# A change to a kernel

A Trainium2 kernel in raw Bass. Each change is traced through the code before it is run; then its result is given, and at the end why.

## The inputs

From the reference program:

~~~python
D_MODEL = 1024
BATCH = 1
SEQ = 512
DEPTH = 1
HEAD_DIM = 64
DSA_HEADS = 8
DIFF_HEADS = 4
DIFF_DIM = 64
IDX_HEADS = 8
IDX_DIM = 64
TOPK_MAX = 256
D_FF = 4 * D_MODEL
ROPE_THETA = 10000.0
EPS = 1e-6
Q_BLOCK = 128
NEG = -1e30
DSA_W = DSA_HEADS * HEAD_DIM
DIFF_W = DIFF_HEADS * 2 * DIFF_DIM
MIX_W = DSA_W + DIFF_W
IN_SIZES = (DSA_W, DSA_W, DSA_W,
            IDX_HEADS * IDX_DIM, IDX_DIM, IDX_HEADS,
            DIFF_W, DIFF_W, DIFF_W)
IN_COLS = int(sum(IN_SIZES))
SPLIT_POINTS = tuple(int(v) for v in np.cumsum(IN_SIZES)[:-1])
f32 = jnp.float32
N_HEADS_ATTN = 8
N_KV_HEADS = 2
HEAD_DIM_ATTN = 64
ATTN_GROUP = N_HEADS_ATTN // N_KV_HEADS
WINDOW = 128
ATTN_BLOCK = WINDOW
N_REL_BUCKETS = 32
REL_MAX_DISTANCE = 128
N_HEADS_MLSTM = 4
HEAD_DIM_MLSTM = 128
MLSTM_CHUNK = 64
CONV_WIDTH = 5
ATTN_Q_W = N_HEADS_ATTN * HEAD_DIM_ATTN
ATTN_KV_W = N_KV_HEADS * HEAD_DIM_ATTN
MLSTM_W = N_HEADS_MLSTM * HEAD_DIM_MLSTM
MLSTM_GATE_W = 2 * 2 * N_HEADS_MLSTM
def setup_inputs(seed=0):
    out = dict(first_inputs(seed))
    for name, value in second_inputs(seed + 1).items():
        if name != "x":
            out[name + "_2"] = value
    return out
def setup_inputs(seed=0):
    import zlib
    import numpy as np
    out = dict(_drawn_inputs(seed))
    spreads = {}
    factors = {'g_post_mix': 2.721,
     'g_pre_mlp': 2.857,
     'g_post_mlp': 2.903,
     'lambda_q1': 8.0,
     'norm1_g_2': 8.0,
     'attn_q_gain_2': 8.0,
     'attn_k_gain_2': 8.0,
     'attn_sink_2': 8.0,
     'rel_bias_table_2': 2.926,
     'mlstm_conv_b_2': 64.0,
     'mlstm_out_gain_2': 8.0,
     'merge_b_2': 8.0,
     'norm2_g_2': 4.714,
     'b_router_group_2': 5.27,
     'b_router_expert_2': 7.163}
    for name, (base, spread) in spreads.items():
        noise = np.random.default_rng([zlib.crc32(name.encode()), seed]).standard_normal(out[name].shape)
        drawn = base * np.exp(spread * noise) if base else spread * noise
        out[name] = __import__('jax').numpy.asarray(drawn.astype(out[name].dtype))
    for name, factor in factors.items():
        out[name] = (out[name] * factor).astype(out[name].dtype)
    return out
~~~

## The kernel

This version passes the check below. Parts that the changes do not touch are left out, as marked.

~~~python
import math
from contextlib import ExitStack
import numpy as np
import concourse.bass as bass
from concourse import mybir
F32 = mybir.dt.float32
I32 = mybir.dt.int32
ALU = mybir.AluOpType
ACT = mybir.ActivationFunctionType
AX = mybir.AxisListType
P = 128
D = 1024
SEQ = 512
NT = SEQ // P
KT = D // P
HD = 64
# ... lines 17 to 26 left out
DM = 128
MROWS = 36
# ... lines 29 to 36 left out
QA2, KVA2, QM, KM, VM, OM, GM, MG = 0, 512, 768, 1280, 1792, 2304, 2816, 2832
def build(nc, io, out):
    ctx = ExitStack()
    with ctx:
        def sb(name, shape, dt=F32):
            return ctx.enter_context(nc.sbuf_tensor(name, shape, dt))
        def sem(name):
            return ctx.enter_context(nc.semaphore(name))
        ps = ctx.enter_context(nc.psum_tensor("ps", [P, 8, 512], F32))
        W = sb("W", [P, 6 * 4096])
        ring = [W[:, s * 4096:(s + 1) * 4096] for s in range(2)]
        R = W[:, 2 * 4096:]
        expert_w = [[W[:, (3 * s + j) * 4096:(3 * s + j + 1) * 4096] for j in range(3)] for s in (1, 0)]
        x = sb("x", [P, NT, D])
        hT = sb("hT", [P, KT, SEQ])
        mix = sb("mix", [P, NT, D])
        yT = sb("yT", [P, KT, SEQ])
        cbuf = sb("cbuf", [P, 8 * 516])
        stage = sb("stage", [P, 2, D])
        smb = sb("smb", [P, 4, 512])
        ptb = sb("ptb", [P, 2, 512])
# ... lines 58 to 74 left out
        hss, hstd, hrs = col(32), col(32), col(32)
# ... lines 76 to 104 left out
        qkT = R[:, 0:4096].rearrange("p (c t) -> p c t", c=8)
        vext = R[:, 4096:6160].rearrange("p (i h e) -> p i h e", i=NT, h=4)
        sigT = R[:, 6160:8208].rearrange("p (c t) -> p c t", c=4)
        bias = R[:, 8208:11280].rearrange("p (h t) -> p h t", h=8)
        qT = R[:, 11280:13328].rearrange("p (c t) -> p c t", c=4)
        kdup = R[:, 13328:14352].rearrange("p (g t) -> p g t", g=2)
        va2 = R[:, 14352:14864].rearrange("p (i c) -> p i c", i=NT)
        E = R[:, 8208:12304].rearrange("p (s j t) -> p s j t", s=2, j=NT)
# ... lines 113 to 119 stand in the diff
        lfw = gw[2].rearrange("p (q i c) -> p q i c", q=3, i=NT)
        rows = yT[0:MROWS, 0:4, :]
        one_row = yT[0:MROWS, 4, :]
        zero_row = yT[0:MROWS, 5, :]
        selr = yT[0:MROWS, 6:8, :].rearrange("p a (r m) -> p (a r) m", m=P)
        onehot = smb[0:NE, 1, :]
        wmask = smb[0:8, 2, :]
        bline = smb[0:8, 3, :]
# ... lines 128 to 139 left out
        mergeb = sb("mergeb", [P, 16])
# ... lines 141 to 197 left out
        w1, w2 = io["w_in"][0], io["w_in_2"][0]
        def cols_of(w, a, n):
            return w[:, a:a + n].rearrange("(k p) c -> p k c", p=P)
# ... lines 201 to 205 left out
        C_DOWN = C_UP + 8
# ... lines 207 to 209 left out
        C_MERGE = C_P2 + len(chunks2)
        C_WO2 = C_MERGE + 6
        def ring_view(c, k, n):
            return ring[c % 2][:, 0:k * n].rearrange("p (k n) -> p k n", k=k)
# ... lines 214 to 223 left out
        ring_load = [sem(f"ring_load{s}") for s in range(2)]
        branch_load, gates_load = sem("branch_load"), sem("gates_load")
        up_prod, up_kept, up_read, u_out = sem("up_prod"), sem("up_kept"), sem("up_read"), sem("u_out")
        w_sums, t_sums = sem("w_sums"), sem("t_sums")
# ... lines 228 to 232 left out
        proj_done = sem("proj_done")
# ... lines 234 to 239 left out
        probT_done, pt_ready, pv_done = sem("probT_done"), sem("pt_ready"), sem("pv_done")
        o_sq, o_ss, o_std, o_evac = sem("o_sq"), sem("o_ss"), sem("o_std"), sem("o_evac")
        y_done, x_ready = sem("y_done"), sem("x_ready")
# ... lines 243 to 252 left out
        grow_done, grow_evac, scan_done, gcol_done, acol_ready, em_ready = (
            sem("grow_done"), sem("grow_evac"), sem("scan_done"), sem("gcol_done"), sem("acol_ready"),
            sem("em_ready"))
# ... lines 256 to 263 stand in the diff
            sem("sel_ready"), sem("rank_done"), sem("slots_ready"), sem("y_zero"))
        wr_load, masks_ready = sem("wr_load"), sem("masks_ready")
        fetches = sem("fetches")
# ... lines 267 to 277 left out
        y_gather = [[sem(f"y_gather{c}_{i}") for i in range(NT)] for c in range(2)]
        add_done, out_store = sem("add_done"), sem("out_store")
        G1 = [("rope", 0, c, qiT[:, c, :]) for c in range(4)]
# ... lines 281 to 290 left out
        G2 = [("vm", b, i) for i in range(NT)]
# ... lines 292 to 294 left out
        BESIDE = len(G2)
# ... lines 296 to 305 left out
        units = []
# ... lines 307 to 325 left out
        for n in range(NT):
            lo, hi = max(0, n - 1), min(NT, n + 2)
# ... lines 328 to 347 left out
        PAIRS = [(units[u], units[u + 1]) for u in range(N_UNITS1, len(units), 2)]
        def beside(a):
            n, last = len(G2) - BESIDE, len(PAIRS) + 1
            return range(BESIDE + n * min(a, last) // last, BESIDE + n * min(a + 1, last) // last)
        MAPS = m
        chunk_done = {}
        for g, it_ in enumerate(G1 + G2):
            chunk_done[it_[1]] = (proj_done, g + 1)
# ... lines 356 to 363 stand in the diff
        UP_ORDER += [(c, name) for c in range(2) for name in PRODUCTS[2:]]
        UP_ORDER += [(c, name) for c in range(2, 8) for name in PRODUCTS]
        DOWN_ORDER = [(n, name) for n in range(6) for name in PRODUCTS]
        DOWN_ORDER += [(n, name) for n in (6, 7) for name in PRODUCTS[:5]]
        DOWN_ORDER += [(n, name) for name in PRODUCTS[5:] for n in (6, 7)]
# ... lines 369 to 376 left out
        for q in range(8):
            chunk_done[C_UP + q] = (up_prod, up_count(q, "P4"))
            chunk_done[C_DOWN + q] = (down_prod, down_count(q, "P4" if q != 6 else "P3"))
        READ_BY = dict(P2=1, P6=2, P3=4, P7=5, P5=6, P4=7)
        def up_bank(c, name):
            return (4 + 7 * c + PRODUCTS.index(name)) % 8
        def up_bank_free(c, name):
            p = PRODUCTS.index(name)
            if p == 0:
                return up_read, 7 * (c - 1)
# ... lines 387 to 392 stand in the diff
        def turn_bank(n, i, half):
            if n == T_MLP and i == NT - 1:
                return half
# ... lines 396 to 398 left out
        def _(sp):
            for i in range(NT):
                sp.dma_start(x[:, i, :], io["x"][0, i * P:(i + 1) * P, :]).then_inc(x_load[i], 16)
            def load(c, src):
                if c >= 2:
                    sp.wait_ge(*chunk_done[c - 2])
                k, n = src.shape[1], src.shape[2]
                dst = kv_view(c) if c == C_GATES else ring_view(c, k, n)
                sp.dma_start(dst, src).then_inc(ring_load[c % 2], 16)
# ... lines 408 to 410 left out
            for name, pattern in VECS:
                src = io[name][0].rearrange(pattern, p=P)
                sp.dma_start(vec_rows[row:row + src.shape[0], :], src).then_inc(gain_load, 16)
# ... lines 414 to 420 left out
            def small_in(dst, src):
                smalls.append(dst)
                sp.dma_start(dst, src, allow_slow_non_contiguous=True).then_inc(small_load, 16)
# ... lines 424 to 436 left out
            sp.dma_start(onehot, io["bucket_onehot"]).then_inc(onehot_load, 16)
            sp.dma_start(wmask, io["window_mask"]).then_inc(onehot_load, 16)
            for c in range(2, C_UP):
                load(c, chunks[c])
            for n in range(2):
                sp.wait_ge(y_done, n + 1)
                sp.dma_start(up_view(n), up_cols(slice(n * 512, (n + 1) * 512))).then_inc(ring_load[n], 16)
            for n in range(2, 8):
                if n < 4:
                    sp.wait_ge(ring_load[n % 2], 16 * ((C_UP + n) // 2))
                sp.wait_ge(*chunk_done[C_WO + n - 2 if n < 4 else C_UP + n - 2])
                sp.dma_start(up_view(n), up_cols(slice(n * 512, (n + 1) * 512))).then_inc(ring_load[n % 2], 16)
            for n in range(8):
                half, q = n // 4, n % 4
                load(C_DOWN + n, io["w_down"][0][q * 1024:(q + 1) * 1024, half * 512:(half + 1) * 512]
                     .rearrange("(k p) c -> p k c", p=P))
            sp.wait_ge(w_sums, 32 + 4 * 7)
            for n, src in enumerate(chunks2):
                load(C_P2 + n, src)
# ... lines 456 to 465 stand in the diff
                                 io[name][0][:, half * 512:(half + 1) * 512].rearrange("(k p) c -> p k c", p=P)
                                 ).then_inc(sm, 16)
            for half in range(2):
                load(C_WO2 + half, cols_of(io["w_out_2"][0], 512 * half, 512))
            names = ("w_expert_gate_2", "w_expert_up_2", "w_expert_down_2")
            views = [[expert_w[s][j].rearrange("p (k n) -> p k n", k=k) for j, k in enumerate((8, 8, 4))] for s in range(2)]
            source = [io[nm_].rearrange("l e (p k) n -> (l e) p k n", p=P) for nm_ in names[:2]]
            source += [io[names[2]].rearrange("l e (k p) n -> (l e) p k n", p=P)]
# ... lines 474 to 479 stand in the diff
            for j in (2, first, 1 - first):
                sp.wait_ge(*(slot_free[j] if j < 2 else (u_done, 8)))
                if j == 1 - first:
                    sp.wait_ge(turn_evac, 48)
                sp.dma_start(views[1][j], source[j][1]).then_inc(loads[j][1], 16)
            with sp.Fori(0, NE // 2 - 1) as it:
                for s in range(2):
                    e = it * 2 + (2 + s)
                    for j, used in enumerate((ex["gub"], ex["gub"], ex["downb"])):
                        sp.wait_ge(used, it * 2 + (s + 1))
                        sp.dma_start(views[s][j], source[j][e]).then_inc(loads[j][s], 16)
            sp.wait_ge(job_ready, 1)
            sp.wait_ge(ex["downb"], NE)
            n = sp.value_load(njobs[0:1, 0:1], min_val=0, max_val=MAXJOBS)
            with sp.If(n > 0):
                with sp.Fori(0, n) as j:
                    which = sp.value_load(jobs[0:1, bass.ds(j, 1)], min_val=0, max_val=NE - 1)
                    sp.wait_ge(ov["free"], j + 1)
                    for q, nm_ in enumerate(("wg", "wu", "wd")):
                        sp.dma_start(views[0][q], source[q][which]).then_inc(ov[nm_], 16)
            for i in range(NT):
                sp.wait_ge(add_done, NT + i + 1)
                sp.dma_start(out[0, i * P:(i + 1) * P, :], x[:, i, :]).then_inc(out_store, 16)
            sp.wait_ge(out_store, 16 * NT)
        @block.gpsimd
        def _(pool):
            step = [0]
            def then(ins):
                step[0] += 1
                ins.then_inc(zero_ready, 1)
                pool.wait_ge(zero_ready, step[0])
            for t, v in ((ident, 0.0), (cmask, 0.0), (fmask, 0.0), (ones, 0.0)):
                then(pool.memset(t[:, :], v))
            then(pool.affine_select(out=ident[:, :], in_=ident[:, :], compare_op=ALU.not_equal, fill=1.0,
                                    base=0, pattern=[[-1, P]], channel_multiplier=1))
            then(pool.affine_select(out=cmask[:, 384:512], in_=cmask[:, 384:512], compare_op=ALU.is_ge, fill=NEG,
                                    base=0, pattern=[[-1, P]], channel_multiplier=1))
            then(pool.affine_select(out=fmask[:, :], in_=fmask[:, :], compare_op=ALU.is_ge, fill=NEG,
                                    base=0, pattern=[[1, P]], channel_multiplier=-1))
# ... lines 519 to 536 left out
            pool.dma_start(bias, skew).then_inc(bias_load, 16)
            then(pool.memset(yT[0:MROWS, :, :], 0.0))
            then(pool.memset(one_row, 1.0))
            for dr in range(2):
                then(pool.affine_select(out=selr[:, 4 * dr:4 * dr + 4, :], in_=selr[:, 4 * dr:4 * dr + 4, :],
# ... lines 542 to 552 stand in the diff
            pool.affine_select(out=ltri, in_=ltri, compare_op=ALU.is_ge, fill=1.0,
                               base=0, pattern=[[-1, P]], channel_multiplier=1).then_inc(masks_ready, 1)
            pool.wait_ge(y_zero, 16)
# ... lines 556 to 588 left out
        def _(pe):
# ... lines 590 to 596 left out
            def turn(n, tiles=range(NT)):
                for i in tiles:
                    src = (mix if n in (T_MIX, T_BR) else None)
                    if n in NORM:
                        pe.wait_ge(turn_src, 4 * NORM[n] + i + 1)
                    elif n == T_MIX:
                        pe.wait_ge(o_evac, 2 * i + 2)
                    else:
                        pe.wait_ge(o_evac, 2 * NT + i + 1)
                        pe.wait_ge(mnorm_done, i + 1)
                    for half in range(2):
                        b = turn_bank(n, i, half)
                        take(b)
                        for k in range(4):
                            f = (4 * half + k) * P
                            t = src[:, i, f:f + P] if src is not None else stage[:, i % 2, f:f + P]
                            ins = pe.transpose(ps[:, b, k * P:(k + 1) * P], t, ident[:, :])
                        ins.then_inc(turn_done, 1)
                        turns[0] += 1
                        free_when[b] = (turn_evac, turns[0])
            chunk_seen = [-1]
            def use_chunk(c):
                if c != chunk_seen[0]:
                    pe.wait_ge(ring_load[c % 2], 16 * (c // 2 + 1))
                    chunk_seen[0] = c
            def group(bank, wait, value):
                take(bank)
                free_when[bank] = (wait, value)
# ... lines 625 to 630 left out
            for g, (kind, c, j, _) in enumerate(G1):
                bank = 4 + g % 4
                use_chunk(c)
                if kind in ("rope", "ki"):
# ... lines 635 to 637 left out
                    wv = ring_view(c, KT, 512 if kind == "rope" else 72)
# ... lines 639 to 641 left out
                elif kind == "val":
                    vals += 1
                    group(bank, val_done, vals)
                    wv = ring_view(c, KT, 512)
# ... lines 646 to 845 left out
            def dense(n):
# ... lines 847 to 850 left out
                if kind in ("conv", "qnorm", "knorm", "om"):
# ... lines 852 to 860 left out
                    wv = kv_view(c) if kind == "knorm" else ring_view(c, KT, 512)
# ... lines 862 to 883 left out
                ins.then_inc(proj_done, 1)
# ... lines 885 to 892 left out
            for n in range(BESIDE):
                dense(n)
            pe.wait_ge(kdup_done, 2)
# ... lines 896 to 903 stand in the diff
                    group(j, sw_done, 4 * (2 * h + 1) + j + 1)
                    pe.matmul(ps[:, j, :], qkT[:, 4 + h, j * P:(j + 1) * P], qkT[:, h, :],
                                    start=True, stop=True).then_inc(qk_done, 1)
            def num(r):
                h, dr = r // 2, r % 2
                pe.wait_ge(sw_done, 4 * (r + 1))
                group(6, hsum_done, r + 1)
# ... lines 911 to 917 left out
                ins.then_inc(num_done, 1)
            def window_pairs():
                def scores(p):
                    if p < 4:
                        pe.wait_ge(qkn_done, 2 + p)
                    for un in PAIRS[p]:
                        m = un["m"]
                        q, k, _ = un["maps"][0]
# ... lines 926 to 936 left out
                def values(p):
                    for un in PAIRS[p]:
# ... lines 939 to 948 left out
                        ins.then_inc(pv_done, 1)
# ... lines 950 to 960 left out
            window_pairs()
            pe.wait_ge(qk_ready, 8)
            pe.wait_ge(acol_ready, 1)
# ... lines 964 to 995 stand in the diff
                for j in range(4):
                    for br_ in range(2):
                        bank = (2 * bo + br_) % 4
                        group(bank, u_done, bo + 1)
                        for k in range(4):
                            ins = pe.matmul(ps[:, bank, :],
                                            ring[c % 2][:, br_ * 2048 + k * 512 + j * P:br_ * 2048 + k * 512 + (j + 1) * P],
                                            yT[:, 4 * br_ + k, :], start=(k == 0), stop=(k == 3))
                    bo += 1
                    ins.then_inc(y_done, 1)
                ydone[0] += 4
            pe.wait_ge(u_done, 8)
# ... lines 1008 to 1138 left out
        def _(act):
            steps = [0]
            def then(ins):
                steps[0] += 1
                ins.then_inc(ac, 1)
                act.wait_ge(ac, steps[0])
# ... lines 1145 to 1199 left out
            def attention(us):
# ... lines 1201 to 1217 left out
                for a in range(len(us) + 6):
# ... lines 1219 to 1222 left out
                    for lag, part in ((4, 0), (5, 1)):
                        if 0 <= a - lag < len(us):
# ... lines 1225 to 1234 left out
                            else:
                                act.wait_ge(o_ss, i + 1)
                                act.activation(hstd[:, 4 * i:4 * i + 4], hss[:, 4 * i:4 * i + 4], ACT.Sqrt,
                                               bias=epsc[:, 0:1], scale=1.0 / P).then_inc(o_std, 1)
# ... lines 1239 to 1263 left out
            def head_std(q):
# ... lines 1265 to 1267 left out
                act.activation(stage[:, 1, (q % 2) * 512:(q % 2) * 512 + 512], ps[:, q % 4, :], ACT.Sqrt,
                               bias=epsc[:, 0:1], scale=1.0 / HD).then_inc(hstd_done, 1)
            def dense(n):
                nonlocal qn
                kind, _, c = G2[n]
# ... lines 1273 to 1281 left out
                if kind == "conv":
                    at = n - BESIDE
# ... lines 1284 to 1297 left out
                elif kind == "va2":
# ... lines 1299 to 1311 left out
                    act.activation(kdup[0:64, 1, :], kdup[64:128, 1, :], ACT.Copy).then_inc(kdup_done, 1)
                else:
                    act.activation(sigT[:, c, :], src, ACT.Copy).then_inc(sig_done, 1)
# ... lines 1315 to 1319 left out
            def window_pairs():
                def exps(p):
                    for un in PAIRS[p]:
                        m, w = un["m"], un["w"]
                        act.wait_ge(negmax, m + 1)
                        act.activation(es[:, m - M1:m - M1 + 1], sink[:, un["h"]:un["h"] + 1], ACT.Exp,
                                       bias=nm[:, m:m + 1])
# ... lines 1327 to 1329 left out
                def take_turned(p):
                    for un in PAIRS[p]:
                        u, w = un["u"], un["w"]
                        act.wait_ge(probT_done, u + 1)
                        act.wait_ge(pv_done, u - 1)
                        act.activation(ptb[:, u % 2, 0:w], ps[:, 2 + u % 2, 0:w], ACT.Copy).then_inc(pt_ready, 1)
# ... lines 1336 to 1341 left out
                        take_turned(a - 1)
                    for n in beside(a):
                        dense(n)
# ... lines 1345 to 1351 stand in the diff
                    act.wait_ge(num_done, r - 1)
                for j in range(NT):
                    a_col = colsb[:, 0, j, 32 * dr + h:32 * dr + h + 1]
                    act.activation(E[:, r % 2, j, j * P:(j + 1) * P], nmd[:, r % 2, j, :], ACT.Exp, bias=a_col
# ... lines 1356 to 1388 stand in the diff
                if a >= 1:
                    i = a - 1
                    act.wait_ge(turn_src, 4 * NORM[T_N2] + i + 1)
                    act.dma_start(h_dram[i * P:(i + 1) * P, :], stage[:, i % 2, :]).then_inc(h_store[i % 2], 16)
            for n in range(2):
                act.wait_ge(r_exp, n + 1)
                if n == 0:
                    act.activation(r_ge, r_gd, ACT.Exp).then_inc(r_exp_done, 1)
                else:
                    act.activation(r_x2, r_dv, ACT.Exp).then_inc(r_exp_done, 1)
# ... lines 1399 to 1403 left out
            def rows_a(n, s):
                act.wait_ge(ex["downa"], n)
                act.activation(ys[0:64, s, 0:512], ps[0:64, 4, :], ACT.Copy)
                act.activation(ys[0:64, s, 512:1024], ps[64:128, 4, :], ACT.Copy).then_inc(ex["ysa"], 1)
# ... lines 1408 to 1433 left out
        def _(dve):
            steps = [0]
            def then(ins):
                steps[0] += 1
                ins.then_inc(dv, 1)
                dve.wait_ge(dv, steps[0])
# ... lines 1440 to 1630 left out
            def wide(v):
                return v.rearrange("p (a b) -> p a b", a=2)
# ... lines 1633 to 1719 left out
                dve.tensor_tensor(ptb[:, 0, :], s1, bank["P2"], ALU.add).then_inc(up_read, 1)
# ... lines 1721 to 1725 left out
                dve.tensor_tensor(acc, s1, bank["P6"], ALU.add).then_inc(up_read, 1)
# ... lines 1727 to 1729 left out
                dve.tensor_tensor(both, acc, bank["P5"], ALU.add).then_inc(up_read, 1)
# ... lines 1731 to 1734 left out
                dve.tensor_tensor(ptb[:, 1, :], both, bank["P3"], ALU.add).then_inc(up_read, 1)
                dve.wait_ge(up_prod, up_count(c, "P7"))
                dve.tensor_tensor(acc, acc, bank["P7"], ALU.add).then_inc(up_read, 1)
# ... lines 1738 to 1742 left out
                dve.tensor_tensor(spare, acc, bank["P5"], ALU.add).then_inc(up_read, 1)
                dve.wait_ge(u_out, 4 * c + 1)
                dve.wait_ge(up_prod, up_count(c, "P4"))
                dve.tensor_tensor(ptb[:, 0, :], acc, bank["P4"], ALU.subtract).then_inc(up_read, 1)
# ... lines 1747 to 1760 left out
                    dve.tensor_tensor(col_[0], wide(s1), wide(ps[:, DOWN_BANK["P2"], :]), ALU.add).then_inc(down_read, 1)
# ... lines 1762 to 1764 left out
                    dve.tensor_tensor(acc, s1, ps[:, DOWN_BANK["P6"], :], ALU.add).then_inc(down_read, 1)
                    dve.wait_ge(down_read, read + 2)
                    dve.tensor_tensor(both, acc, ps[:, DOWN_BANK["P5"], :], ALU.add).then_inc(down_read, 1)
# ... lines 1768 to 1771 left out
                    dve.tensor_tensor(col_[1], wide(both), wide(ps[:, DOWN_BANK["P3"], :]), ALU.add).then_inc(down_read, 1)
# ... lines 1773 to 1781 left out
                    dve.tensor_tensor(acc, acc, ps[:, DOWN_BANK["P7"], :], ALU.add).then_inc(down_read, 1)
                    dve.wait_ge(down_read, read + 5)
                    dve.tensor_tensor(col_[3], wide(acc), wide(ps[:, DOWN_BANK["P5"], :]), ALU.add).then_inc(down_read, 1)
# ... lines 1785 to 1787 left out
                    dve.tensor_tensor(col_[2], wide(acc), wide(ps[:, DOWN_BANK["P4"], :]), ALU.subtract).then_inc(down_read, 1)
# ... lines 1789 to 1815 left out
            def dense(n):
                nonlocal qn
                kind, _, c = G2[n]
# ... lines 1819 to 1839 left out
                elif kind == "conv":
                    at = n - BESIDE
# ... lines 1842 to 1858 left out
                elif kind == "om" and c == 0:
# ... lines 1860 to 1872 left out
                    dve.tensor_scalar(rows[:, 3, :], rows[:, 3, :], -1.0, None, ALU.mult).then_inc(scan_done, 1)
# ... lines 1874 to 1902 left out
            dve.wait_ge(em_ready, 1)
            def masked_m(r):
                tri = (fmask[:, :] if r % 2 == 0 else cmask[:, 384:512])
# ... lines 1906 to 1912 stand in the diff
                    dve.wait_ge(qk_done, 4 * (r // 2) + j + 1)
                    lo, hi = (j * P, 512) if r % 2 == 0 else (0, (j + 1) * P)
                    if j == 0:
                        dve.wait_ge(wexp_done, 7 * (r + 1))
                    dve.scalar_tensor_tensor(out=E[:, r % 2, j, lo:hi], in0=ps[:, j, lo:hi], scalar=DM ** -0.5,
                                             in1=E[:, r % 2, j, lo:hi], op0=ALU.mult, op1=ALU.mult).then_inc(sw_done, 1)
            def head_sum(r):
                h, dr = r // 2, r % 2
                dve.wait_ge(num_done, r + 1)
                nd = ps[:, 6:8, 0:258].rearrange("p b (c e) -> p b c e", e=DM + 1)
                d0, d1 = mden[:, 0, :], mden[:, 1, :]
                then(dve.tensor_copy(d0.rearrange("p (b c) -> p b c", b=2), nd[:, :, :, DM]))
                then(dve.scalar_tensor_tensor(out=d1, in0=d0, scalar=-1.0, in1=d0, op0=ALU.mult, op1=ALU.max))
                then(dve.tensor_tensor(d1, d1, colsb[:, 1, :, 32 * dr + h], ALU.max))
                then(dve.reciprocal(d0, d1))
                at = slice(512 + h * DM, 512 + (h + 1) * DM)
                for b_ in range(2):
                    dst = mix[:, 2 * b_:2 * b_ + 2, at]
                    tmp = stage[:, 0, b_ * 256:(b_ + 1) * 256].rearrange("p (c e) -> p c e", c=2)
                    ins = dve.tensor_tensor(dst if dr == 0 else tmp, nd[:, b_, :, 0:DM],
                                            bc(d0[:, 2 * b_:2 * b_ + 2], DM), ALU.mult)
                    if dr == 0:
                        if b_ == 1:
                            ins.then_inc(hsum_done, 1)
                    else:
                        then(ins)
# ... lines 1939 to 1976 stand in the diff
                at = x[:, i, half * 512:(half + 1) * 512]
                dve.tensor_tensor(at, at, ps[:, 2 * i + half, :], ALU.add).then_inc(x_ready, 1)
            for i in range(NT):
# ... lines 1980 to 2004 left out
            dve.tensor_tensor(r_gd, gl, bc(r_gm, NG), ALU.subtract).then_inc(r_exp, 1)
# ... lines 2006 to 2050 left out
            for c in range(2):
                at = block_tok[:, NT * c:NT * (c + 1), :]
# ... lines 2053 to 2150 left out
def kernel(**inputs):
# ... lines 2152 to 2156 left out
    for name, a in {**given, **shape_constants()}.items():
        arrays[f"in_{name}"] = a
        io[name] = nc.dram_tensor(f"in_{name}", a.shape, mybir.dt.from_np(a.dtype), kind="ExternalInput").ap()
# ... lines 2160 to 2163 left out
~~~

## The check

Each version is built for the chip and then run in the instruction-level simulator with its race detector on. The run must end, and the outputs must be finite and agree with the reference within bounds. A version can fail by a data race, a semaphore race, a deadlock, NaN or inf, wrong values, a read of memory that it has not written, or a refusal by the build. The simulator fills memory that was never written with NaN and refuses most reads of bytes that still belong to an earlier tile.

## Change 1, to the kernel above

~~~diff
--- before.py
+++ after.py
@@ -113,7 +113,18 @@
         nmd = R[:, 12304:13328].rearrange("p (s j t) -> p s j t", s=2, j=NT)
         convin = cbuf[:, :].rearrange("p (c t) -> p c t", c=8)
         merged = cbuf[:, 0:4096].rearrange("p (c t) -> p c t", c=8)
-        gates = R[:, 0:4096].rearrange("p (b c t) -> p b c t", b=2, c=4)
+        def gate_view(c):
+            base = cbuf if c < 2 else R
+            return base[:, 2048 * (c % 2):2048 * (c % 2 + 1)].rearrange("p (j t) -> p j t", j=4)
+        def parts(v):
+            return v.rearrange("p (k n) -> p k n", k=4)
+        gate_h = [parts(R[:, 13328:14352]), parts(R[:, 14352:15376]),
+                  parts(ptb[:, :, :].rearrange("p a b -> p (a b)")), parts(stage[:, 1, :])]
+        gate_w = [[parts(smb[:, 2 * n:2 * n + 2, :].rearrange("p a b -> p (a b)")) for n in range(2)]
+                  + [parts(yT[:, 4:6, :].rearrange("p a b -> p (a b)"))],
+                  [parts(R[:, 10256 + 1024 * n:11280 + 1024 * n]) for n in range(3)]]
+        gate_tmp = [[yT[:, 0, :], yT[:, 1, :], yT[:, 2, :], R[:, 15376:15888]],
+                    [R[:, 8208 + 512 * n:8720 + 512 * n] for n in range(4)]]
         gw = [gb[:, a:b] for a, b in ((0, 64), (64, 352), (352, 448), (448, 736))]
         G = gw[0].rearrange("p (i c) -> p i c", i=NT)
         GL = gw[1].rearrange("p (q i r) -> p q i r", q=2, i=NT)
@@ -256,8 +267,9 @@
         mb_done, nmd_done, wexp_done, qk_done, sw_done, num_done, hsum_done = (
             sem("mb_done"), sem("nmd_done"), sem("wexp_done"), sem("qk_done"), sem("sw_done"),
             sem("num_done"), sem("hsum_done"))
-        msq_done, mss_done, mstd_done, mnorm_done = sem("msq_done"), sem("mss_done"), sem("mstd_done"), sem("mnorm_done")
+        mnorm_done = sem("mnorm_done")
         gate_sig, u_done = sem("gate_sig"), sem("u_done")
+        gate_prod, gate_kept, gate_read = sem("gate_prod"), sem("gate_kept"), sem("gate_read")
         logits_done, r_exp, r_exp_done = sem("logits_done"), sem("r_exp"), sem("r_exp_done")
         h_store = [sem(f"h_store{s}") for s in range(2)]
         sel_ready, rank_done, slots_ready, y_zero = (
@@ -356,8 +368,8 @@
         for half in range(2):
             chunk_done[C_WO + half] = (y_done, 7 + half)
             for br_ in range(2):
-                chunk_done[C_MERGE + 3 * half + br_] = (proj_done, len(G1) + len(G2) + 8 * half + 4 * (br_ + 1))
-            chunk_done[C_MERGE + 3 * half + 2] = (y_done, 8 + 4 * (half + 1))
+                chunk_done[C_MERGE + 2 * half + br_] = (gate_prod, 7 * (2 * half + br_ + 1))
+            chunk_done[C_MERGE + 4 + half] = (y_done, 8 + 4 * (half + 1))
             chunk_done[C_WO2 + half] = (y_done, 16 + 4 * (half + 1))
         PRODUCTS = ("P1", "P2", "P5", "P6", "P3", "P7", "P4")
         UP_ORDER = [(c, name) for c in range(2) for name in PRODUCTS[:2]]
@@ -387,6 +399,9 @@
             if p == 1:
                 return up_kept, c
             return up_read, 7 * (c - 1) + READ_BY[PRODUCTS[p - 1]]
+        GATE_READ = dict(P2=1, P6=2, P3=4, P7=5, P4=7)
+        def gate_bank(n):
+            return 5 if n < 14 else 4 + n % 4
         DOWN_BANK = dict(P1=4, P2=5, P5=6, P6=7, P3=0, P7=1, P4=2)
         T_PRE, T_MIX, T_MLP, T_N1, T_BR, T_N2 = range(6)
         NORM = {T_PRE: 0, T_MLP: 1, T_N1: 2, T_N2: 3}
@@ -456,10 +471,10 @@
                 if C_P2 + n == C_GATES:
                     sp.dma_start(gates_view(C_GATES), cols_of(w2, GM, 16)).then_inc(gates_load, 16)
             for half in range(2):
-                c = C_MERGE + 3 * half
-                load(c, cols_of(w2, MG + 512 * half, 512))
-                load(c + 1, cols_of(w2, MG + D + 512 * half, 512))
-                c += 2
+                for br_ in range(2):
+                    load(C_MERGE + 2 * half + br_, cols_of(w2, MG + D * br_ + 512 * half, 512))
+            for half in range(2):
+                c = C_MERGE + 4 + half
                 sp.wait_ge(*chunk_done[c - 2])
                 for j, (name, sm) in enumerate((("w_branch_attn_2", ring_load[c % 2]), ("w_branch_mlstm_2", branch_load))):
                     sp.dma_start(ring[c % 2][:, j * 2048:(j + 1) * 2048].rearrange("p (k n) -> p k n", k=4),
@@ -474,6 +489,8 @@
             loads = (wg_load, wu_load, wd_load)
             sp.wait_ge(turn_evac, 40)
             for j in range(3):
+                if j == 1:
+                    sp.wait_ge(gate_read, 28)
                 sp.dma_start(views[0][j], source[j][0]).then_inc(loads[j][0], 16)
             slot_free = {c % 2: chunk_done[c] for c in (C_WO2, C_WO2 + 1)}
             first = C_WO2 % 2
@@ -542,11 +559,42 @@
                                         compare_op=ALU.not_equal, fill=1.0, base=-32 * dr,
                                         pattern=[[-1, 4], [0, P]], channel_multiplier=1))
             pool.memset(GL[:, :, :, :], 0.0).then_inc(const_ready, 1)
+            def gate_h_sum(n, a, b):
+                pool.tensor_tensor(gate_h[n], a, b, ALU.subtract).then_inc(t_sums, 1)
+                pool.wait_ge(t_sums, 37 + n)
+            def gate_w_sums(c):
+                wv = ring_view(C_MERGE + c, KT, 512)
+                a11, a12, a21, a22 = (wv[:, 4 * k:4 * k + 4, 256 * n:256 * n + 256] for n in range(2) for k in range(2))
+                s1_, s2_, s4_ = gate_w[c // 2]
+                pool.wait_ge(ring_load[(C_MERGE + c) % 2], 16 * ((C_MERGE + c) // 2 + 1))
+                if c % 2:
+                    pool.wait_ge(gate_prod, 7 * c - 1)
+                pool.tensor_tensor(s1_, a21, a22, ALU.add).then_inc(w_sums, 1)
+                pool.wait_ge(w_sums, 64 + 4 * c + 1)
+                pool.tensor_tensor(s2_, s1_, a11, ALU.subtract).then_inc(w_sums, 1)
+                pool.wait_ge(w_sums, 64 + 4 * c + 2)
+                pool.tensor_tensor(s4_, a12, s2_, ALU.subtract).then_inc(w_sums, 1)
+                pool.wait_ge(gate_prod, 7 * c + 3)
+                pool.tensor_tensor(s1_, a11, a21, ALU.subtract).then_inc(w_sums, 1)
+                pool.wait_ge(w_sums, 64 + 4 * c + 4)
+            b11, b12, b21, b22 = (hT[:, 4 * k:4 * k + 4, 256 * t:256 * t + 256] for k in range(2) for t in range(2))
+            pool.wait_ge(pv_done, len(units))
+            pool.wait_ge(scan_done, 1)
+            gate_h_sum(0, b12, b11)
+            gate_h_sum(1, b22, gate_h[0])
+            gate_h_sum(2, b22, b12)
+            gate_h_sum(3, gate_h[1], b21)
+            for c in range(2):
+                gate_w_sums(c)
+            pool.wait_ge(num_done, 8)
+            pool.wait_ge(wexp_done, 56)
+            gate_w_sums(2)
             pool.wait_ge(hsum_done, 8)
             pool.dma_start(gb[:, :], io["norm2_g_2"].partition_broadcast(P).rearrange("p o d -> p (o d)")).then_inc(gb_load, 16)
             for dst, name in ((wr[:, :, 0:NG], "w_router_group_2"), (wr[:, :, NG:NG + NE], "w_router_expert_2")):
                 pool.dma_start(dst, io[name][0].rearrange("(p k) e -> p k e", p=P), allow_slow_non_contiguous=True
                                ).then_inc(wr_load, 16)
+            gate_w_sums(3)
             pool.wait_ge(u_done, 8)
             then(pool.memset(allone, 1.0))
             then(pool.memset(ltri, 0.0))
@@ -896,8 +944,8 @@
             pe.wait_ge(va2_done, 2)
             def bcast_m(r):
                 h, dr = r // 2, r % 2
-                group(4 + r % 2, wexp_done, 7 * (r + 1))
-                pe.matmul(ps[:, 4 + r % 2, :], selr[:, dr * 4 + h, :], rows[0:MROWS, 3, :],
+                group(4, wexp_done, 7 * (r + 1))
+                pe.matmul(ps[:, 4, :], selr[:, dr * 4 + h, :], rows[0:MROWS, 3, :],
                           start=True, stop=True).then_inc(mb_done, 1)
             def qk(h):
                 for j in range(NT):
@@ -964,32 +1012,68 @@
             pe.wait_ge(em_ready, 1)
             pe.wait_ge(vext_done, 4)
             pe.wait_ge(vone_done, 1)
+            def gate_product(n):
+                c, name = n // 7, PRODUCTS[n % 7]
+                bank = gate_bank(n)
+                use_chunk(C_MERGE + c)
+                wv = ring_view(C_MERGE + c, KT, 512)
+                w_s, h_s = gate_w[c // 2], gate_h
+                if name == "P1":
+                    lhs, rhs = wv[:, 0:4, 0:256], hT[:, 0:4, 0:256]
+                    group(bank, gate_kept, 2 * c + 1)
+                elif name == "P5":
+                    lhs, rhs = w_s[0], h_s[0]
+                    pe.wait_ge(w_sums, 64 + 4 * c + 1)
+                    pe.wait_ge(t_sums, 37)
+                    group(bank, gate_kept, 2 * c + 2)
+                else:
+                    if name == "P2":
+                        lhs, rhs = wv[:, 4:8, 0:256], hT[:, 4:8, 0:256]
+                    elif name == "P6":
+                        lhs, rhs = w_s[1], h_s[1]
+                        pe.wait_ge(w_sums, 64 + 4 * c + 2)
+                        pe.wait_ge(t_sums, 38)
+                    elif name == "P3":
+                        lhs, rhs = w_s[2], hT[:, 4:8, 256:512]
+                        pe.wait_ge(w_sums, 64 + 4 * c + 3)
+                    elif name == "P7":
+                        lhs, rhs = w_s[0], h_s[2]
+                        pe.wait_ge(w_sums, 64 + 4 * c + 4)
+                        pe.wait_ge(t_sums, 39)
+                    else:
+                        lhs, rhs = wv[:, 4:8, 256:512], h_s[3]
+                        pe.wait_ge(t_sums, 40)
+                    group(bank, gate_read, 7 * c + GATE_READ[name])
+                for j in range(2):
+                    for k in range(4):
+                        ins = pe.matmul(ps[:, bank, 256 * j:256 * j + 256], lhs[:, k, j * P:(j + 1) * P], rhs[:, k, :],
+                                        start=(j == 0 and k == 0), stop=(j == 1 and k == 3))
+                ins.then_inc(gate_prod, 1)
             bcast_m(0)
+            gate_product(0)
             qk(0)
-            bcast_m(1)
+            gate_product(1)
+            following = iter(range(2, 14))
             for r in range(8):
-                if r + 2 < 8:
-                    bcast_m(r + 2)
-                if r % 2 and r < 7:
-                    qk(r // 2 + 1)
+                if r < 7:
+                    bcast_m(r + 1)
+                gate_product(next(following))
                 num(r)
-            def merge_gates(half):
-                for br_ in range(2):
-                    c = C_MERGE + 3 * half + br_
-                    use_chunk(c)
-                    for j in range(4):
-                        gs = 8 * half + 4 * br_ + j
-                        group(4 + gs % 4, gate_sig, gs + 1)
-                        for k in range(KT):
-                            ins = pe.matmul(ps[:, 4 + gs % 4, :], ring_view(c, KT, 512)[:, k, j * P:(j + 1) * P],
-                                            hT[:, k, :], start=(k == 0), stop=(k == KT - 1))
-                        ins.then_inc(proj_done, 1)
-                        if half == 0 and br_ == 1 and j < 2:
-                            turn(T_BR, [2 * j, 2 * j + 1])
+                if r % 2:
+                    gate_product(next(following))
+                    if r < 7:
+                        qk(r // 2 + 1)
+            for n in range(14, 21):
+                gate_product(n)
+            turn(T_BR, [0, 1])
+            for n in (21, 22):
+                gate_product(n)
+            turn(T_BR, [2, 3])
+            for n in range(23, 28):
+                gate_product(n)
             bo = 0
             for half in range(2):
-                merge_gates(half)
-                c = C_MERGE + 3 * half + 2
+                c = C_MERGE + 4 + half
                 pe.wait_ge(turn_evac, 40)
                 use_chunk(c)
                 pe.wait_ge(branch_load, 16 * (half + 1))
@@ -1345,7 +1429,7 @@
             window_pairs()
             act.wait_ge(pv_done, len(units))
             act.wait_ge(acol_ready, 1)
-            for r in range(8):
+            def weights_out(r):
                 h, dr = r // 2, r % 2
                 act.wait_ge(nmd_done, r + 1)
                 if r >= 2:
@@ -1356,33 +1440,54 @@
                                    ).then_inc(wexp_done, 1)
                     lo, hi = ((j + 1) * P, 512) if dr == 0 else (0, j * P)
                     if lo < hi:
-                        act.activation(E[:, r % 2, j, lo:hi], ps[:, 4 + r % 2, lo:hi], ACT.Exp, bias=a_col
+                        act.activation(E[:, r % 2, j, lo:hi], ps[:, 4, lo:hi], ACT.Exp, bias=a_col
                                        ).then_inc(wexp_done, 1)
+            def gate_keep(n):
+                c, name = n // 7, PRODUCTS[n % 7]
+                if name not in ("P1", "P5"):
+                    return
+                first = name == "P1"
+                act.wait_ge(gate_prod, n + 1)
+                if c:
+                    act.wait_ge(gate_read, 7 * (c - 1) + (2 if first else 6))
+                act.activation(gate_tmp[c // 2][0 if first else 1], ps[:, gate_bank(n), :], ACT.Copy).then_inc(gate_kept, 1)
+            def gate_sigmoids(c, upper):
+                half, br_ = c // 2, c % 2
+                act.wait_ge(gate_read, 7 * c + (7 if upper else 4))
+                for j in ((2, 3) if upper else (0, 1)):
+                    b_ = 8 * br_ + 4 * half + j
+                    act.activation(gate_view(c)[:, j, :], gate_view(c)[:, j, :], ACT.Sigmoid, bias=mergeb[:, b_:b_ + 1]
+                                   ).then_inc(gate_sig, 1)
+            gate_keep(0)
+            weights_out(0)
+            following = iter(range(2, 14))
+            for r in range(8):
+                if r < 7:
+                    weights_out(r + 1)
+                for _ in range(1 + r % 2):
+                    gate_keep(next(following))
             act.wait_ge(sig_done, 4)
             act.activation(sigT[:, :, :], sigT[:, :, :], ACT.Sigmoid).then_inc(sig_done, 1)
             act.wait_ge(hsum_done, 8)
             for a in range(NT + 1):
                 if a < NT:
                     if a >= 2:
-                        act.wait_ge(mss_done, a - 1)
-                    act.activation(stage[:, a % 2, 0:512], mix[:, a, 512:1024], ACT.Square).then_inc(msq_done, 1)
+                        act.wait_ge(o_ss, NT + a - 1)
+                    act.activation(stage[:, 0, (a % 2) * 512:(a % 2) * 512 + 512], mix[:, a, 512:1024], ACT.Square
+                                   ).then_inc(o_sq, 1)
                 if a >= 1:
-                    act.wait_ge(mss_done, a)
+                    act.wait_ge(o_ss, NT + a)
                     at = 16 + 4 * (a - 1)
                     act.activation(hstd[:, at:at + 4], hss[:, at:at + 4], ACT.Sqrt, bias=epsc[:, 0:1], scale=1.0 / DM
-                                   ).then_inc(mstd_done, 1)
-            gs = 0
-            for half in range(2):
-                for br_ in range(2):
-                    for j in range(4):
-                        bank = 4 + gs % 4
-                        gs += 1
-                        act.wait_ge(proj_done, len(G1) + len(G2) + gs)
-                        if half:
-                            act.wait_ge(u_done, j + 1)
-                        b_ = 8 * br_ + 4 * half + j
-                        act.activation(gates[:, br_, j, :], ps[:, bank, :], ACT.Sigmoid, bias=mergeb[:, b_:b_ + 1]
-                                       ).then_inc(gate_sig, 1)
+                                   ).then_inc(o_std, 1)
+            for c in range(2):
+                gate_sigmoids(c, False)
+                gate_sigmoids(c, True)
+            for c in (2, 3):
+                for n in (7 * c, 7 * c + 2):
+                    gate_keep(n)
+                gate_sigmoids(c, False)
+                gate_sigmoids(c, True)
             for a in range(NT + 1):
                 if a < NT:
                     norm(T_N2, a)
@@ -1906,7 +2011,7 @@
                 dve.wait_ge(mb_done, r + 1)
                 if r >= 2:
                     dve.wait_ge(wexp_done, 7 * (r - 1))
-                dve.tensor_tensor(nmd[:, r % 2, :, :], ps[:, 4 + r % 2, :].rearrange("p (j t) -> p j t", j=NT),
+                dve.tensor_tensor(nmd[:, r % 2, :, :], ps[:, 4, :].rearrange("p (j t) -> p j t", j=NT),
                                   tri.unsqueeze(1).broadcast_to([P, NT, P]), ALU.add).then_inc(nmd_done, 1)
             def weigh(r):
                 for j in range(NT):
@@ -1939,38 +2044,74 @@
                         ins = dve.tensor_tensor(dst, dst, tmp, ALU.add)
                         if b_ == 1:
                             ins.then_inc(hsum_done, 1)
+            def gate_post(n):
+                c, name = n // 7, PRODUCTS[n % 7]
+                first, fifth, acc_, both_ = gate_tmp[c // 2]
+                out_ = gate_view(c)
+                bank = ps[:, gate_bank(n), :]
+                at = 7 * c
+                if name in ("P1", "P5"):
+                    return
+                dve.wait_ge(gate_prod, n + 1)
+                if name == "P2":
+                    dve.wait_ge(gate_kept, 2 * c + 1)
+                    dve.tensor_tensor(out_[:, 0:2, 0:256], wide(first), wide(bank), ALU.add).then_inc(gate_read, 1)
+                elif name == "P6":
+                    dve.wait_ge(gate_kept, 2 * c + 2)
+                    if c:
+                        dve.wait_ge(gate_read, at)
+                    dve.tensor_tensor(acc_, first, bank, ALU.add).then_inc(gate_read, 1)
+                    dve.wait_ge(gate_read, at + 2)
+                    dve.tensor_tensor(both_, acc_, fifth, ALU.add).then_inc(gate_read, 1)
+                elif name == "P3":
+                    dve.wait_ge(gate_read, at + 3)
+                    dve.tensor_tensor(out_[:, 0:2, 256:512], wide(both_), wide(bank), ALU.add).then_inc(gate_read, 1)
+                elif name == "P7":
+                    dve.tensor_tensor(acc_, acc_, bank, ALU.add).then_inc(gate_read, 1)
+                    dve.wait_ge(gate_read, at + 5)
+                    dve.tensor_tensor(out_[:, 2:4, 256:512], wide(acc_), wide(fifth), ALU.add).then_inc(gate_read, 1)
+                else:
+                    dve.tensor_tensor(out_[:, 2:4, 0:256], wide(acc_), wide(bank), ALU.subtract).then_inc(gate_read, 1)
             masked_m(0)
+            gate_post(1)
+            following = iter(range(2, 14))
             for r in range(8):
                 if r < 7:
                     masked_m(r + 1)
+                if r:
+                    head_sum(r - 1)
                 weigh(r)
-                if r >= 1:
-                    head_sum(r - 1)
+                for _ in range(1 + r % 2):
+                    gate_post(next(following))
             head_sum(7)
             for a in range(NT + 1):
                 if a < NT:
-                    dve.wait_ge(msq_done, a + 1)
+                    dve.wait_ge(o_sq, NT + a + 1)
                     at = 16 + 4 * a
-                    dve.tensor_reduce(hss[:, at:at + 4], stage[:, a % 2, 0:512].rearrange("p (h e) -> p h e", h=4),
-                                      AX.X, ALU.add).then_inc(mss_done, 1)
+                    dve.tensor_reduce(hss[:, at:at + 4], stage[:, 0, (a % 2) * 512:(a % 2) * 512 + 512].rearrange("p (h e) -> p h e", h=4),
+                                      AX.X, ALU.add).then_inc(o_ss, 1)
                 if a >= 1:
                     i = a - 1
                     at = 16 + 4 * i
-                    dve.wait_ge(mstd_done, i + 1)
+                    dve.wait_ge(o_std, NT + i + 1)
                     then(dve.reciprocal(hrs[:, at:at + 4], hstd[:, at:at + 4]))
                     mv = mix[:, i, 512:1024].rearrange("p (h e) -> p h e", h=4)
                     dve.tensor_tensor(mv, mv, bc(hrs[:, at:at + 4], DM), ALU.mult).then_inc(mnorm_done, 1)
+            for n in range(14, 21):
+                gate_post(n)
             dve.wait_ge(sig_done, 5)
             for i in range(NT):
                 take_turned(T_BR, i)
+            for n in range(21, 28):
+                gate_post(n)
             for half in range(2):
                 for j in range(4):
                     bo = 4 * half + j
                     dve.wait_ge(y_done, 8 + bo + 1)
                     dve.wait_ge(gate_sig, 8 * half + 4 + j + 1)
                     a_, b_ = merged[:, bo, :], stage[:, 0, (j % 2) * 512:(j % 2) * 512 + 512]
-                    dve.tensor_tensor(a_, gates[:, 0, j, :], ps[:, (2 * bo) % 4, :], ALU.mult)
-                    then(dve.tensor_tensor(b_, gates[:, 1, j, :], ps[:, (2 * bo + 1) % 4, :], ALU.mult))
+                    dve.tensor_tensor(a_, gate_view(2 * half)[:, j, :], ps[:, (2 * bo) % 4, :], ALU.mult)
+                    then(dve.tensor_tensor(b_, gate_view(2 * half + 1)[:, j, :], ps[:, (2 * bo + 1) % 4, :], ALU.mult))
                     dve.tensor_tensor(a_, a_, b_, ALU.add).then_inc(u_done, 1)
             def add_half(half, i):
                 dve.wait_ge(y_done, 16 + 4 * half + i + 1)
~~~

### Trace

1. The hunks in order.
 - Views: `gates` goes. `gate_view` comes (cbuf for c<2, R[0:4096] for c=2,3), with `gate_h` (R, ptb, stage[:,1]), `gate_w` (smb, yT 4:6, R 10256:13328) and `gate_tmp` (yT 0:3, R).
 - Semaphores: the `m*` trio goes; `gate_prod`, `gate_kept`, `gate_read` come.
 - `chunk_done`: gate chunks are C_MERGE+0..3, branch chunks are C_MERGE+4 and +5.
 - `gate_bank`: 5 for n<14, else 4+n%4.
 - SP: four gate loads, then two branch pairs on ring_load and `branch_load`; expert load j==1 waits `gate_read` 28.
 - Pool: four h sums (`t_sums` 37..40) and 16 weight sums (`w_sums` 65..80).
 - PE: `bcast_m` in bank 4 only; 28 products woven into the r loop; the branch loop follows all of them.
 - ACT and DVE: `weights_out`, `gate_keep`, `gate_sigmoids`, `gate_post`; the mlstm norm moves to o_sq/o_ss/o_std and stage[:,0]; `head_sum` precedes `weigh`.

2. Algebra. `a11,a12,a21,a22` run over n then k, `b11..b22` over k then t. The sums are S1=a21+a22, S2=S1-a11, S4=a12-S2, S3=a11-a21; T1=b12-b11, T2=b22-T1, T3=b22-b12, T4=T2-b21. The outputs are P1+P2, U2+P5+P3, U2+P7+P5 and U2+P7-P4, with U2=P1+P6. These are the right four blocks, at rows 0:2 or 2:4 and columns 0:256 or 256:512. Values agree.

3. PSUM flags. One bank holds two 256-column halves, with `start=(j == 0 and k == 0)`. The Trainium skill's PSUM page says the first matmul clears bits for the whole bank and later ones overwrite where a bit is clear. Half j=1 overwrites on k=0, then accumulates. Legal and correct.

4. Counts for c=0. `gate_read`: P2 gives 1, P6 gives 2 and 3, P3 gives 4, P7 gives 5 and 6, P4 gives 7. `GATE_READ` P6=2, P3=4, P7=5, P4=7 each name the last read of that bank. ACT's c=1 keeps wait 2 (both reads of `first`) and 6 (both reads of `fifth`). For c=3 they wait 16 and 20. These fit.

5. Can Pool overwrite S1 early? S3 goes to `s1_` after `gate_prod, 7 * c + 3`, where P5 is third. For c=1 it waits 6 (P7 of c=0 done), for c=3 it waits 20. Closed.

6. Deadlock in the r loop. r=0: `bcast_m(1)` needs wexp 7 from `weights_out(0)`; product 2 needs gate_read 1 from `gate_post(1)`, which follows keep(0). `num(0)` needs `weigh(0)`, behind `masked_m(1)`, whose mb_done 2 is already issued. r=3: product 7 needs gate_read 7 from `gate_post(6)`, after `weigh(3)`; nothing there needs product 7. r=5: product 10 needs gate_kept 4 from keep(9), behind `weights_out(6)`, whose num_done 5 and nmd_done 7 are reachable. Last trip, r=7: product 12 waits gate_read 12, product 13 waits 14-2, that is `7 + 5`=12 for the bank before it, in order. No cycle.

7. Correction to step 6: bank 5 free values are set by the previous product. Product 12 (P7) follows P3 of c=1 and waits 11; product 13 (P4) follows P7 and waits 12. Both come from DVE posts of r=7 or earlier: post(11) runs in r=6, post(12) in r=7 after `weigh(7)`. PE runs `num(7)` between products 12 and 13, so it advances.

8. Banks after 14. Product 14 takes bank 6 on hsum_done 8, which also covers bank 7 for product 15. Bank 4 was last freed by wexp 56. DVE posts 14..20 precede `take_turned`, so yT is overwritten only after yT 0:3 and 4:6 were read. Turns [2,3] need only products 21 and 22 before them, and those wait gate_kept 5 (or later) and reads already due. Closed.

9. Aliases. `merged[:, j]` equals `gate_view(0)[:, j]`: an in-place product, then `gate_view(1)[:, j]` is read. Half 1 overwrites the cbuf part of view 1, no longer needed. E and nmd bytes are reused by Pool after num_done 8 and wexp 56. kdup, va2, ptb and smb wait all pv_done. Expert load j=0 covers R 4096:8192, vext and all but the last 16 columns of sigT, both finished at turn_evac 40; j=1,2 wait gate_read 28. Other users of stage[:,1] before the Pool write are in lines left out.

10. Ring semaphores. C_MERGE+2 is loaded after `gate_prod` 7. P7 of c=0 needs w_sums 68, so Pool's reads of that slot and PE's ring_load wait are both past. C_MERGE+4 waits 21 and C_MERGE+5 waits 28, likewise. Ring data is safe.

11. What of `branch_load`, one semaphore for both halves? SP for half 0: `sp.wait_ge(*chunk_done[c - 2])` is gate_prod 21, then a DMA to `branch_load` +16. SP for half 1: gate_prod 28, then another DMA to `branch_load` +16, with no wait on `branch_load` or on any consumer of half 0. PE: all 28 products come first, and only then `pe.wait_ge(branch_load, 16 * (half + 1))`, value 16.

12. Does another line order the second DMA after that wait? The removed `merge_gates(half)` sat inside the half loop. Half 1's gates, whose proj_done released the second branch load, came after PE's wait for 16. Now gate_prod 28 is reached before that wait. `turn_evac, 40` and `use_chunk` on PE do not hold SP. Nothing closes it.

13. Consequence. Two DMAs can be in flight on one semaphore while PE waits for 16. The Trainium skill's DMA page says each engine finishes independently, DMAs on a queue do not complete in order, and two in flight sharing one semaphore can satisfy a wait before the first has landed. The up loads show a guard of this kind, `sp.wait_ge(ring_load[n % 2], 16 * ((C_UP + n) // 2))`, absent here.

14. Weighing. Products, aliases and cycles hold as far as printed. The unordered pair of `branch_load` increments exists by program structure on every run. The forecast is that the race detector reports a wait that different increments can meet; a data race on the branch weights is its sequel.

Verdict before the run: it fails with a semaphore race (chance of passing: 7 in 100).

### Result

The version failed with a semaphore race.

~~~text
SemaphoreRace: SP (I-160) increments semaphore 113:branch_load from 16 to 32 and is not ordered after PE (I-3850)'s wait for it >= 16, which can be met by SP (I-157) (incremented it to 16) and also by this update: on hardware the wait may pass after either.
~~~

## Trying a fix

Steps 11 to 13 found it: I-157 and I-160 are SP's half 0 and half 1 `w_branch_mlstm_2` loads, raising `branch_load` to 16 and 32, and I-3850 is PE's half 0 wait. The repair tried here is to hold half 1's load until half 0's has landed.

~~~diff
--- before.py
+++ after.py
@@ -477,4 +477,6 @@
                 c = C_MERGE + 4 + half
                 sp.wait_ge(*chunk_done[c - 2])
+                if half:
+                    sp.wait_ge(branch_load, 16)
                 for j, (name, sm) in enumerate((("w_branch_attn_2", ring_load[c % 2]), ("w_branch_mlstm_2", branch_load))):
                     sp.dma_start(ring[c % 2][:, j * 2048:(j + 1) * 2048].rearrange("p (k n) -> p k n", k=4),
~~~

The second increment now follows the full first one, which PE's wait counted, so only half 0's load can meet 16. The new wait needs nothing from PE beyond `gate_prod` 21, already awaited, so it adds no cycle. The pair's `ring_load` increments go to different semaphores by parity. The remaining risk is a second fault behind this one, such as an early write over `yT` or `stage` used in left-out lines. Chance of passing: 77 in 100.

The patched version passed the check.

The pass confirms the cause: with half 1's pair held until `branch_load` reaches 16, the race is gone and no second fault shows; it was not run on a chip. This cures the fault. It gives up having both `w_branch_mlstm_2` loads in flight together. It also holds half 1's `w_branch_attn_2` load, which signals its own `ring_load` semaphore, so that part is more order than needed.

## Why change 1 failed

An increment that a wait did not count is safe when it is ordered after the wait, or after the increments that the wait counted; this rule comes from the race detector. Before the change, half 1's branch load waited for `proj_done` from that half's gates, which PE issued after half 0's wait. On a chip (not run), the Trainium skill's DMA page supports harm: PE could multiply stale ring bytes.

The trace in hindsight. Steps 11 and 12 decided it, and the run bears them out.

Step 1 is false in "28 products woven into the r loop": products 0 and 1 come before that loop, 2 to 13 run in it, and 14 to 27 come after it.

Step 10 is too wide in "Ring data is safe": the `w_branch_mlstm_2` half of each branch chunk also lies in the ring, and its landing is signalled on `branch_load`, which that step did not weigh.

Step 6 is false in "product 12 waits gate_read 12": its bank was last set by product 11, so it waits for 7 + 4 = 11. Step 7 corrects this.

Step 8 is false in "those wait gate_kept 5". That value guards bank 6 after product 14 and releases product 18. By the `group` lines, products 21 and 22 follow 17 and 18 in banks 5 and 6, giving `gate_read` 16 and 18, unless the left-out part of `turn_bank` uses those banks.

Step 9 left earlier users of `stage[:, 1]` open. It is false that they are all in left-out lines: the write in `head_std` is printed. The patched version keeps those writes and passed the check.

To carry over. When a loop's work is hoisted ahead of a consumer's DMA wait, check whether its completion signal also released the next load on that same semaphore; the next increment must still follow either the consumer's earlier wait or the increments that this wait counts.
